# A change to a kernel

A Trainium2 kernel in raw Bass. Each change is traced through the code before it is run; then its result is given, and at the end why.

## The inputs

From the reference program:

~~~python
D_MODEL = 1024
BATCH = 1
SEQ = 512
DEPTH = 1
CHUNK = 64
ROPE_THETA = 10000.0
RMS_EPS = 1e-6
NEG_INF = -1e30
A_HEADS = 8
A_HEAD_DIM = 64
A_WIDTH = A_HEADS * A_HEAD_DIM
IDX_HEADS = 8
IDX_DIM = 64
IDX_ROPE_DIM = 32
TOPK_MAX = 256
SPARSE_Q_BLOCK = 32
B_HEADS = 8
B_NOPE_DIM = 64
B_ROPE_DIM = 32
B_QK_DIM = B_NOPE_DIM + B_ROPE_DIM
B_V_DIM = 64
B_WIDTH = B_HEADS * B_V_DIM
Q_LORA = 384
KV_LORA = 256
DENSE_Q_BLOCK = 128
D_MIX = A_WIDTH + B_WIDTH
IN_SPLITS = (A_WIDTH, A_WIDTH, A_WIDTH, A_WIDTH, IDX_HEADS * IDX_DIM, IDX_DIM, IDX_HEADS,
             Q_LORA, KV_LORA, B_ROPE_DIM, B_WIDTH)
D_IN = 4 * A_WIDTH + IDX_HEADS * IDX_DIM + IDX_DIM + IDX_HEADS + Q_LORA + KV_LORA + B_ROPE_DIM + B_WIDTH
DEPTH_2 = 4
N_MIXERS = 3
BLOCK = 128
N_BUCKETS = 32
MAX_DISTANCE = 128
N_BIAS_CH = 16
DA_HEADS = 8
DA_QK_DIM = 64
DA_V_DIM = 2 * DA_QK_DIM
SB_HEADS = 16
SB_DIM = D_MODEL // SB_HEADS
SW_Q_HEADS = 16
SW_KV_HEADS = 4
SW_DIM = 64
SW_WINDOW = 128
D_FF = 2752
def setup_inputs(seed=0):
    out = dict(first_inputs(seed))
    for name, value in second_inputs(seed + 1).items():
        if name != "x":
            out[name + "_2"] = value
    return out
def setup_inputs(seed=0):
    import zlib
    import numpy as np
    out = dict(_drawn_inputs(seed))
    spreads = {}
    factors = {'norm_gain': 3.956,
     'a_q_norm': 8.0,
     'a_k_norm': 8.0,
     'b_q_latent_norm': 8.0,
     'b_kv_latent_norm': 8.0,
     'b_q_norm': 8.0,
     'b_k_norm': 8.0,
     'sw_sinks_2': 64.0,
     'rel_bias_2': 2.798,
     'attn_norm_2': 8.0,
     'ffn_norm_2': 8.0,
     'da_lambda_2': 8.0,
     'da_subln_2': 8.0,
     'sw_w_qkv_2': 5.435,
     'ffn_conv_b_2': 8.0}
    for name, (base, spread) in spreads.items():
        noise = np.random.default_rng([zlib.crc32(name.encode()), seed]).standard_normal(out[name].shape)
        drawn = base * np.exp(spread * noise) if base else spread * noise
        out[name] = __import__('jax').numpy.asarray(drawn.astype(out[name].dtype))
    for name, factor in factors.items():
        out[name] = (out[name] * factor).astype(out[name].dtype)
    return out
~~~

## The kernel

This version passes the check below. Parts that the changes do not touch are left out, as marked.

~~~python
from contextlib import ExitStack
from itertools import chain as joined
import math
import numpy as np
import concourse.bass as bass
from concourse import mybir
F32 = mybir.dt.float32
F32R = mybir.dt.float32r
ALU = mybir.AluOpType
ACT = mybir.ActivationFunctionType
AX = mybir.AxisListType
P = 128
S = 512
D = 1024
KT = D // P
TT = S // P
CHUNK = 64
EPS = 1e-6
# ... lines 19 to 26 left out
N_LAYERS = 4
# ... lines 28 to 30 left out
DOWN_K = (8, 8, 6)
UP_PIECES = F_TILES
DOWN_PIECES = 4 * len(DOWN_K)
N_CH = 16
# ... lines 35 to 41 stand in the diff
BAND_OFF = (0, 128, 384, 640)
CAUSAL_W = [P * (i + 1) for i in range(TT)]
TURN_BASE = (0, 512, 1024, 896)
CAUSAL_TURN = [[(BLOCK_OFF[i] + P * k, TURN_BASE[k] + P * (i - k)) for k in range(i + 1)] for i in range(TT)]
BAND = [(P * max(i - 1, 0), P * min(i + 1, 2)) for i in range(TT)]
# ... lines 47 to 52 left out
C_FFN = C_ATTN + N_LAYERS * KT
C_FINAL = C_FFN + N_LAYERS * KT
C_SUBLN = C_FINAL + KT
# ... lines 56 to 71 left out
    def at(self, name, k):
        return self.base.get(name, 0) + k
# ... lines 74 to 78 left out
PAIRS_B = B_HEADS // 2
# ... lines 80 to 85 left out
def pair_units():
# ... lines 87 to 91 left out
    return {u: n for n, u in enumerate(order)}
# ... lines 93 to 99 left out
    return range(done, done + table[unit])
ROOTS = {"q_latent": (0, 0, TT), "q_b": (1, 0, 32), "kv_latent": (2, 32, TT), "k_b": (3, 32, 32),
         "k_a": (4, 0, 32), "q_a": (5, 32, 32)}
# ... lines 103 to 108 stand in the diff
V_UNIT = [6 * g + 5 for g in range(TILES // 2)]
WINDOW_Q_UNIT = [2, 3] + [t + 4 for t in range(2, TILES)]
WINDOW_V_UNIT = 5
# ... lines 112 to 115 left out
def plan_stages():
    def residual(parts):
        return {"piece": 4 * parts, "unit_ready": 8, "unit_taken": 8, "part_used": 4 * (parts - 1),
# ... lines 119 to 125 stand in the diff
        n = len(PIECES_OF[mixer])
        t = {"piece": n, "pu_ready": 2 * n, "pu_taken": 2 * n, "su_ready": 8 * TILES, "su_taken": 8 * TILES,
             "r_turned": 1, "rtok_ready": 1, "pv_done": TILES, "oh_ready": TILES, "ol_ready": TILES}
# ... lines 129 to 138 left out
    norm = {"sq_summed": 1, "var_ready": 1, "lnv_ready": 1, "rs_ready": 1, "newton": 2, "r_ready": 1}
    rtok = {"r_turned": 1, "rtok_ready": 1}
    plan = [("first", {"xh_ready": KT, "xl_ready": KT, "sq_ready": KT, "sq_added": KT - 1}),
# ... lines 142 to 154 left out
    for l in range(N_LAYERS):
        plan.append((f"norm_a{l}", norm))
        plan.append((f"mix{l}", mix(MIXER[l])))
        plan += [(f"w_o{l}", residual(1)),
                 (f"norm_f{l}", dict(norm)),
                 (f"up{l}", linear(UP_PIECES, 2 * UP_PIECES, conv_cols=UP_PIECES, tap2=2 * LAST + 1,
                                   tap1=2 * LAST + 1, tap0=2 * LAST + 1, val_moved=1, silu=UP_PIECES, hid=UP_PIECES,
# ... lines 162 to 168 stand in the diff
        for k, v in totals.items():
            at[k] = at.get(k, 0) + v
    return stages, piece_ends(stages)
def piece_ends(stages):
    ends = []
    for name, b in stages.items():
        for j in range(b.totals.get("piece", 0)):
            if name.startswith("mix"):
                ends.append(("pu_ready", b.at("pu_ready", 2 * j + 2)))
            elif name.startswith("down"):
                g, c = divmod(j, len(DOWN_K))
                last = c == len(DOWN_K) - 1
                if g == 3 and name == LAST_DOWN:
                    ends.append(("unit_ready", b.at("unit_ready", 9)))
                    continue
                ends.append(("unit_ready", b.at("unit_ready", 2 * g + 2)) if last else
# ... lines 185 to 199 left out
def project_bank(m, unit):
    return m.turn[:, 512 * (unit - 2):512 * (unit - 1)] if unit in (2, 3) else m.ring[unit % 2][:]
def index_banks(m):
    return [m.turn[:, 0:512], m.turn[:, 512:1024], m.turn[:, 1024:1536], m.out[:]]
class Memory:
    def __init__(self, nc, ctx):
# ... lines 206 to 213 left out
        self.cols = self.keep("cols", [P, N_COLS])
# ... lines 215 to 217 left out
        self.var = self.keep("var", [P, S])
        self.rtok = self.keep("rtok", [P, TT])
        self.eps = self.keep("eps", [P, 1])
# ... lines 221 to 312 left out
        self.sp = [self.at(f"sp{i}", [P, PACKED], o + 69632 + 5120 * i) for i in range(2)]
# ... lines 314 to 330 left out
        self.turn = psum("turn", 1536)
# ... lines 332 to 339 left out
    def at(self, name, shape, offset, dt=F32):
        self.place[name] = offset
        return self.nc.alloc_sbuf_tensor_at(name, shape, dt, offset=offset)
# ... lines 343 to 349 left out
def three_passes(pe, out, w_hi, w_lo, x_hi, x_lo, first, last, weights_stationary=True):
# ... lines 351 to 354 left out
        ins = pe.matmul(out, stationary, moving, start=first and n == 0, stop=last and n == 2)
    return ins
def tensor_program(pe, m, st, plan):
# ... lines 358 to 374 left out
        for half in range(2):
# ... lines 376 to 382 left out
        for half in range(2):
# ... lines 384 to 390 left out
        for half in range(2):
# ... lines 392 to 396 left out
    def token_group(slot, t, k, out):
        w = slice(k * 256, (k + 1) * 256)
        tok = slice(t * P, (t + 1) * P)
# ... lines 400 to 404 left out
        for half in range(2):
# ... lines 406 to 412 left out
    def square_sum(nb):
        pe.wait_ge(m["sq_added"], nb.at("sq_added", 0))
        pe.matmul(m.out[:], m.ones[:], m.var[:], start=True, stop=True).then_inc(m["sq_summed"], 1)
    def bias_diagonals(b):
        for lo, n in ((0, 512), (512, TOEP - 512)):
            ins = pe.matmul(m.turn[0:N_CH, lo:lo + n], m.relb[:], m.onehot[:, lo:lo + n], start=True, stop=True)
        ins.then_inc(m["diag_made"], 1)
    def turn_r(b):
        pe.wait_ge(m["r_ready"], b.at("r_ready", 0))
# ... lines 422 to 469 left out
    def expand_unit(b, n, j, t, lo, cols, width, tiles, sums):
        wait_unit_free(b, n)
        slot, tok = b.slot("piece", j, SLOTS), slice(t * P, (t + 1) * P)
# ... lines 473 to 483 left out
    def heads(b):
        for j in range(6):
            wait_piece(b, j)
            slot, c = b.slot("piece", j, SLOTS), j % 2
            for t in range(TT):
                unit, tok = 2 * (j - c) + t, slice(t * P, (t + 1) * P)
# ... lines 490 to 511 left out
    def expand_q(b):
# ... lines 513 to 518 left out
        sums = latent_sums(m.ring[b.slot("unit_ready", 3, 4)][:, 384:388], (2, 3, 4))
# ... lines 520 to 528 left out
    def expand_kv(b):
# ... lines 530 to 533 left out
        sums = latent_sums(m.out, (0, 1))
        for n in range(KV_UNITS):
            expand_unit(b, n, 0, n // 2, 512 * (n % 2), 512, 1024, [(0, 0), (1, 1)], sums)
    def attn(b, ob):
        work = Work(first_out(ob, b))
# ... lines 539 to 562 left out
        def turn(p, j):
            pe.wait_ge(m["at_ready"], b.at("at_ready", 2 * p + j))
            pe.wait_ge(m[("normed", "normed_1")[j]], b.at(("normed", "normed_1")[j], TT * (p + 1)))
            turn_blocks(m.e_1[p % 2][j], [x for i in range(TT) for x in CAUSAL_TURN[i]]).then_inc(m["turned"], 1)
# ... lines 567 to 580 left out
        for half in range(2):
# ... lines 582 to 585 left out
        for s in range(PAIRS + 2):
# ... lines 587 to 596 left out
            elif s == PAIRS:
                work.fill(5)
            if 1 <= s < PAIRS + 1:
                turn(s - 1, 1)
            if s == PAIRS:
                work.fill(6)
        work.finish()
# ... lines 604 to 622 left out
    def residual(b, xs_of, parts, first=0, groups=4):
        split = "ol_ready" if len(parts) == 1 else "hl_ready"
        tiles = sum(parts)
        for g in range(first, groups):
            for c, nk in enumerate(parts):
# ... lines 628 to 630 left out
                for half in range(2):
# ... lines 632 to 634 left out
                    for k in range(nk):
                        w = slice(k * 256 + half * P, k * 256 + (half + 1) * P)
                        kk = sum(parts[:c]) + k
                        if g == 0 and half == 0:
                            pe.wait_ge(m[split], b.at(split, kk + 1 - tiles))
# ... lines 640 to 649 left out
    def last_features(b, nb):
        def part(unit, c, half, tok):
            slot = b.slot("piece", 3 * len(DOWN_K) + c, SLOTS)
            out = m.ring[b.slot("unit_ready", unit, 4)][:, 0:tok.stop - tok.start]
            if c == 0:
                wait_unit_free(b, unit)
            for k in range(DOWN_K[c]):
                w = slice(k * 256 + half * P, k * 256 + (half + 1) * P)
                kk = sum(DOWN_K[:c]) + k
                if kk == LAST:
                    pe.matmul(out, m.whi[slot][:, w], m.hh[:, LAST, tok], start=False, stop=False)
                    pe.matmul(out, m.wlo[slot][:, w], m.hh[:, LAST, tok], start=False,
                              stop=True).then_inc(m["unit_ready"], 1)
                else:
                    three_passes(pe, out, m.whi[slot][:, w], m.wlo[slot][:, w], m.hh[:, kk, tok], m.hl[:, kk, tok],
                                 kk == 0, False)
                yield
        for c in range(len(DOWN_K)):
            wait_piece(b, 3 * len(DOWN_K) + c)
            for _ in part(6, c, 0, slice(0, S)):
                pass
            for _ in part(7, c, 1, TOKENS[0]):
# ... lines 672 to 678 stand in the diff
        tok = TOKENS[half]
        pe.wait_ge(m["sq_added"], b.at("sq_added", KT - 1 + half))
        if half == 1:
            pe.wait_ge(m["var_ready"], nb.at("var_ready", 1))
        pe.matmul(m.out[:, tok], m.ones[:], m.var[:, tok], start=True, stop=True).then_inc(m["sq_summed"], 1)
    def project(b, mixer, nb):
        yield from first_piece(b, nb, "pu_ready")
        for p, kind in list(enumerate(PIECES_OF[mixer]))[1:]:
# ... lines 687 to 730 left out
    def score_pair(b, t, i, qs, ks, lo, n):
        for j in range(2):
# ... lines 733 to 737 left out
            part = slice(64 * j, 64 * j + 64)
            pe.matmul(m.ring[2 + j][:, 0:n], qs[part, i * P:(i + 1) * P], ks[part, lo:lo + n],
                      start=True, stop=True).then_inc(m["su_ready"], 1)
    def turn_blocks(src, places):
        for at, to in places:
            ins = pe.transpose(m.turn[:, to:to + P], src[:, at:at + P], m.ident[:])
        return ins
    class Work:
        def __init__(self, *parts):
            self.quanta, self.done = joined(*parts), 0
        def fill(self, n):
            for _ in range(n):
                next(self.quanta, None)
            self.done += n
        def fill_to(self, n):
            self.fill(max(0, n - self.done))
# ... lines 754 to 756 left out
    def mix_diff(b, nb, ob):
        work, starts = Work(project(b, "diff", nb), early_out(ob, b, m.ol)), STARTS["diff"]
        def turn(h):
            pe.wait_ge(m["at_ready"], b.at("at_ready", h))
            if h == 0:
                pe.wait_ge(m["pu_taken"], b.at("pu_taken", 4))
            for i in range(TT):
                pe.wait_ge(m["normed"], b.at("normed", TT * h + i + 1))
                ins = turn_blocks(m.e[h % 2][0], CAUSAL_TURN[i])
            ins.then_inc(m["turned"], 1)
# ... lines 767 to 778 left out
        for t in range(TILES):
            work.fill_to(starts[t])
            pe.wait_ge(m["pu_taken"], b.at("pu_taken", K_UNIT[t] + 1))
# ... lines 782 to 793 stand in the diff
        work.fill(5)
        squares(TILES - 1)
        work.finish()
    def mix_stick(b, nb, ob):
        work, starts = Work(project(b, "stick", nb), early_out(ob, b, m.ol)), STARTS["stick"]
        def turn(h):
            pe.wait_ge(m["arg_ready"], b.at("arg_ready", h + 1))
            pe.wait_ge(m["at_ready"], b.at("at_ready", h))
            if h == 0:
                pe.wait_ge(m["pu_taken"], b.at("pu_taken", 4))
            turn_blocks(m.z[h % 4], [x for i in range(TT) for x in CAUSAL_TURN[i]]).then_inc(m["turned"], 1)
# ... lines 805 to 813 left out
                                    m.aT_s[j][:, at:at + S - kk * P], start=kk == 0, stop=kk == TT - 1)
            ins.then_inc(m["pv_done"], 1)
# ... lines 816 to 831 stand in the diff
        work, starts = Work(project(b, "window", nb), early_out(ob, b, m.ol)), STARTS["window"]
        def turn(h):
            pe.wait_ge(m["at_ready"], b.at("at_ready", h))
            pe.wait_ge(m["normed"], b.at("normed", TT * (h + 1)))
            if h == 0:
                pe.wait_ge(m["pu_taken"], b.at("pu_taken", 4))
            turn_blocks(m.e_w[h % 4], [x for i in range(TT) for x in BAND_TURN[i]]).then_inc(m["turned"], 1)
# ... lines 839 to 849 left out
        for t in range(TILES + 2):
            if t < TILES:
                work.fill_to(starts[t])
                pe.wait_ge(m["pu_taken"], b.at("pu_taken", WINDOW_Q_UNIT[t] + 1))
                for i in range(TT):
                    lo, n = BAND[i]
                    score_pair(b, t, i, m.qt[t % 2], m.kd[:, t // 2, :], lo, n)
                    work.fill(1)
            elif t == TILES:
                work.fill(4)
# ... lines 860 to 865 stand in the diff
                work.fill(2 if t < TILES else 3)
        work.finish()
    def up(b, nb):
        for _ in first_piece(b, nb, "unit_ready"):
# ... lines 870 to 875 left out
        for k in range(KT):
            w = slice(k * P, (k + 1) * P)
# ... lines 878 to 880 left out
    for name in plan:
        b = st[name]
# ... lines 883 to 897 left out
        elif name == "attn":
            attn(b, st["w_out"])
        elif name == "w_out":
            residual(b, lambda k: (m.o1h[(k + 4) % KT][:], m.o1l[(k + 4) % KT][:]), (KT,), 2)
        elif name.startswith("mix"):
            run = {"diff": mix_diff, "stick": mix_stick, "window": mix_window}[MIXER[int(name[-1])]]
            run(b, st[f"norm_a{name[-1]}"], st[f"w_o{name[-1]}"])
        elif name.startswith("w_o"):
            residual(b, lambda k: (m.oh[:, k, :], m.ol[:, k, :]), (KT,), 2)
        elif name.startswith("up"):
            up(b, st[f"norm_f{name[-1]}"])
        elif name.startswith("down"):
            last = name == LAST_DOWN
            residual(b, lambda k: (m.hh[:, k, :], m.hl[:, k, :]), DOWN_K, groups=3 if last else 4)
            if last:
                last_features(b, st["norm_last"])
def pool_program(pool, m, st, n_pieces):
    b = st["attn"]
    by_vector = vector_pieces(st)
# ... lines 917 to 921 left out
    for p in range(1, n_pieces):
# ... lines 923 to 925 left out
        if p in by_vector:
            continue
        slot = p % SLOTS
        pool.wait_ge(m["hi_done"], p)
        for q in range(4):
            part = slice(512 * q, 512 * q + 512)
# ... lines 932 to 942 stand in the diff
        sp.dma_start(m.h[:, 2 * q:2 * q + 2, :], d["x"][:, 2 * q:2 * q + 2, :]).then_inc(m[f"x_landed{q}"], 16)
        sp.dma_start(m.raw[0][:, 512 * q:512 * q + 512],
                     d["pieces"][0][:, 512 * q:512 * q + 512]).then_inc(m[f"first_landed{q}"], 16)
    for slot in range(1, SLOTS):
        sp.dma_start(m.raw[slot][:], d["pieces"][slot]).then_inc(m[f"raw{slot}"], 16)
    sp.dma_start(m.cols[:, KT:N_COLS], d["cols"][:, KT:N_COLS]).then_inc(m["cols_landed"], 16)
    spread = lambda t, n: bass.AP(tensor=t.tensor, offset=0, ap=[[0, P], [1, n]])
    sp.dma_start(m.ident[:], d["ident"]).then_inc(m["consts"], 16)
    sp.dma_start(m.onehot[:], d["onehot"]).then_inc(m["consts"], 16)
    sp.dma_start(m.relb[:], d["relb"]).then_inc(m["consts"], 16)
    sp.dma_start(m.rows[:], spread(d["rows"], N_ROWS)).then_inc(m["consts"], 16)
    rows2 = d["rows2"]
    sp.dma_start(m.sinks[:], bass.AP(tensor=rows2.tensor, offset=0, ap=[[0, P], [1, N_CH]])).then_inc(m["consts"], 16)
    sp.dma_start(rearranged(m.lam_in, "p a b c -> p (a b c)"),
                 bass.AP(tensor=rows2.tensor, offset=N_CH, ap=[[0, P], [1, 512]])).then_inc(m["consts"], 16)
    sp.dma_start(m.trig_a[:], d["trig_a"]).then_inc(m["consts"], 16)
    sp.dma_start(m.trig_b[:], d["trig_b"]).then_inc(m["consts"], 16)
    sp.dma_start(m.chunk[:], d["chunk"]).then_inc(m["consts"], 16)
    for p in range(SLOTS, len(ends)):
        signal, count = ends[p - SLOTS]
        sp.wait_ge(m[signal], count)
        sp.dma_start(m.raw[p % SLOTS][:], d["pieces"][p]).then_inc(m[f"raw{p % SLOTS}"], 16)
    finish(sp)
N_CONSTS = 9 * 16
def scalar_program(act, m, d, st, plan, n_pieces, out):
    def split_hi(b, j):
# ... lines 969 to 972 left out
        act.activation(m.whi[p % SLOTS][:], m.raw[p % SLOTS][:], ACT.Copy).then_inc(m["hi_done"], 1)
    def split_x(b, k, gain):
        act.activation(m.xh[:, k, :], m.h[:, k, :], ACT.Copy,
                       scale=m.cols[:, gain + k:gain + k + 1]).then_inc(m["xh_ready"], 1)
    def square(b, k):
        if k >= 3:
            act.wait_ge(m["sq_added"], b.at("sq_added", k - 2))
        dst = m.var[:] if k == 0 else m.sq[:, k % 2, :]
        act.activation(dst, m.h[:, k, :], ACT.Square).then_inc(m["sq_ready"], 1)
    def first(b):
        act.preload_act_table_set("natural_log_exp_and_others")
        act.wait_ge(m["gain_landed"], 16)
        for k in range(KT):
            if k % 2 == 0:
                q = k // 2
                part = slice(512 * q, 512 * q + 512)
                act.wait_ge(m[f"first_landed{q}"], 16)
                act.activation(m.whi[0][:, part], m.raw[0][:, part], ACT.Copy).then_inc(m["first_hi"], 1)
# ... lines 991 to 997 left out
    def norm(b):
        act.wait_ge(m["var_ready"], b.at("var_ready", 1))
        act.activation(m.y[:], m.var[:], ACT.Ln).then_inc(m["lnv_ready"], 1)
        act.wait_ge(m["lnv_ready"], b.at("lnv_ready", 1))
        act.activation(m.y[:], m.y[:], ACT.Exp, scale=-0.5).then_inc(m["rs_ready"], 1)
    def small_rsqrt(name):
        n, at, groups = ROOTS[name]
        y = m.ssy[:, at:at + groups]
        act.wait_ge(m["ssv_ready"], n + 1)
        act.activation(y, m.ssv[:, at:at + groups], ACT.Ln).then_inc(m["ssl_ready"], 1)
        act.wait_ge(m["ssl_ready"], n + 1)
        act.activation(y, y, ACT.Exp, scale=-0.5).then_inc(m["ssy_ready"], 1)
# ... lines 1010 to 1018 left out
    def latent_tile(b, u, k):
        gain = m.cols[:, C_LATENT + k:C_LATENT + k + 1]
        act.wait_ge(m["unit_ready"], b.at("unit_ready", u + 1))
        unit = m.ring[b.slot("unit_ready", u, 4)]
        act.activation(m.ct_h[k][:], unit[:], ACT.Copy, scale=gain).then_inc(m["ct_hi"], 1)
# ... lines 1024 to 1062 left out
    def expand_q(b):
# ... lines 1064 to 1066 left out
        for n in range(UQ_UNITS):
            j, t = divmod(n, TT)
            act.wait_ge(m["unit_ready"], b.at("unit_ready", n + 1))
            act.activation(m.q_b[:, 4 * j:4 * j + 4, t, :],
                           m.ring[b.slot("unit_ready", n, 4)][:, 0:384].rearrange("p (h c) -> p h c", c=B_QK),
                           ACT.Copy, scale=m.latent_scale[:, 1, t:t + 1]).then_inc(m["unit_taken"], 1)
# ... lines 1073 to 1081 left out
    def expand_kv(b):
# ... lines 1083 to 1085 left out
        for n in range(KV_UNITS):
            t, half = divmod(n, 2)
            scale = m.latent_scale[:, 0, t:t + 1]
# ... lines 1089 to 1091 left out
            act.activation(m.v_b[:, t, 256 * half:256 * half + 256].rearrange("p (h c) -> p h c", c=64),
                           unit[:, :, B_NOPE:128], ACT.Copy, scale=scale).then_inc(m["unit_taken"], 1)
# ... lines 1094 to 1110 left out
    def heads(b):
        def take(u):
            x, t = (m.k_a, m.q_a, m.v_a)[u // 4], u % 4
            act.wait_ge(m["unit_ready"], b.at("unit_ready", u + 1))
            act.activation(x[:, t], m.ring[b.slot("unit_ready", u, 4)][:].rearrange("p (f c) -> p f c", c=P), ACT.Copy,
                           scale=m.rtok[:, t:t + 1]).then_inc(m["unit_taken"], 1)
# ... lines 1117 to 1146 left out
    def attn(b):
# ... lines 1148 to 1153 left out
        def take_turned(p, j):
# ... lines 1155 to 1157 left out
            act.activation(m.at_1[j][:], m.turn[:, 0:PACKED], ACT.Copy).then_inc(m["at_ready"], 1)
        def out_high(p):
            act.wait_ge(m["o_taken"], b.at("o_taken", p + 1))
            act.activation(m.o1h[(p + 4) % 8][:], m.ot[p % 2][:], ACT.Copy).then_inc(m["oh_ready"], 1)
# ... lines 1162 to 1183 left out
    def tile_exps(b, t, i, e, widths, offs):
        for j in range(2):
            act.wait_ge(m["su_taken"], b.at("su_taken", 8 * t + 2 * i + j + 1))
            row = e(j)[:, offs[i]:offs[i] + widths[i]]
            act.activation(row, row, ACT.Exp, bias=m.nmax[:, t % 2, j, i:i + 1], scale=-1.0,
                           accum_out=m.lsum[:, t % 2, j, i:i + 1]).then_inc(m["exped"], 1)
    def mix_diff(b, layer):
        scale = 1.0 - lambda_init(layer)
# ... lines 1192 to 1195 left out
        for t in range(TILES + 2):
            hi_at(b, "diff", t, 0)
            if 1 <= t < TILES + 1:
# ... lines 1199 to 1201 left out
                act.activation(m.aT[(t - 1) % 2][:], m.turn[:, 0:PACKED], ACT.Copy).then_inc(m["at_ready"], 1)
            if 2 <= t:
                h = t - 2
                act.wait_ge(m["on_ready"], b.at("on_ready", h + 1))
                act.activation(m.oh[:, h, :], m.od[h % 3][:], ACT.Copy, scale=scale).then_inc(m["oh_ready"], 1)
# ... lines 1207 to 1219 left out
            if 1 <= t < TILES + 1:
                h = t - 1
                act.wait_ge(m["ov_ready"], b.at("ov_ready", h + 1))
                act.activation(m.ov[h % 2][:], m.ov[h % 2][:], ACT.Ln).then_inc(m["oln_ready"], 1)
                act.wait_ge(m["oln_ready"], b.at("oln_ready", h + 1))
                act.activation(m.ov[h % 2][:], m.ov[h % 2][:], ACT.Exp, scale=-0.5).then_inc(m["ors_ready"], 1)
    def take_out(b, t):
        act.wait_ge(m["pv_done"], b.at("pv_done", t + 1))
        act.activation(m.oh[:, t, :], m.out[:], ACT.Copy).then_inc(m["oh_ready"], 1)
    def mix_stick(b):
        act.dma_start(m.strict[:], d["strict"]).then_inc(m["strict_landed"], 16)
        split_hi(b, 2)
        def softplus(h):
            t, j = divmod(h, 2)
            sp = m.sp[j][:]
# ... lines 1235 to 1237 left out
            act.activation(sp, m.z[h % 4][:], ACT.Abs).then_inc(m["absed"], 1)
            act.wait_ge(m["absed"], b.at("absed", h + 1))
            act.activation(sp, sp, ACT.Exp, scale=-1.0).then_inc(m["expabs"], 1)
            act.wait_ge(m["expabs"], b.at("expabs", h + 1))
            act.activation(sp, sp, ACT.Ln, bias=1.0).then_inc(m["lned"], 1)
# ... lines 1243 to 1246 left out
        def weights(h):
            act.wait_ge(m["turned"], b.at("turned", h + 1))
            if h >= 2:
                act.wait_ge(m["pv_done"], b.at("pv_done", h // 2))
            act.activation(m.aT_s[h % 2][:], m.turn[:, 0:PACKED], ACT.Exp).then_inc(m["at_ready"], 1)
        for t in range(TILES + 1):
            hi_at(b, "stick", t, 0)
            if t >= 1:
                above_zero(2 * t - 1)
                weights(2 * t - 2)
# ... lines 1257 to 1267 stand in the diff
    def mix_window(b):
        for q in range(4):
# ... lines 1270 to 1274 left out
        def weights(h):
            act.wait_ge(m["turned"], b.at("turned", h + 1))
            if h >= 2:
                act.wait_ge(m["pv_done"], b.at("pv_done", h // 2))
            act.activation(m.at_w[h % 2][:], m.turn[:, 0:896], ACT.Copy).then_inc(m["at_ready"], 1)
        for t in range(TILES + 2):
            hi_at(b, "window", t, 0)
            if t < TILES:
                for i in range(TT):
                    tile_exps(b, t, i, lambda j: m.e_w[2 * (t % 2) + j], BAND_W, BAND_OFF)
                for j in range(2):
                    act.activation(m.lsink[:, t % 2, j, :], m.nmax[:, t % 2, j, :], ACT.Exp,
                                   bias=m.sinks[:, 2 * t + j:2 * t + j + 1]).then_inc(m["sunk"], 1)
# ... lines 1288 to 1290 left out
            if 1 <= t < TILES + 1:
                weights(2 * t - 2)
                weights(2 * t - 1)
            hi_at(b, "window", t, 2)
    def residual(b, parts, gain, mixer=False):
        if parts > 1:
            act.preload_act_table_set("natural_log_exp_and_others")
        for g in range(4):
# ... lines 1299 to 1301 left out
            for k in (2 * g, 2 * g + 1):
# ... lines 1303 to 1306 left out
                elif k == KT - 1:
                    last_end(b, st["norm_last"], st["final"])
                else:
                    square(b, k)
                    act.activation(m.h[:, k, :], m.h[:, k, :], ACT.Copy,
                                   scale=m.cols[:, C_FINAL + k:C_FINAL + k + 1]).then_inc(m["gained"], 1)
    def last_end(b, nb, fb):
        k = KT - 1
        for half, tok in enumerate(TOKENS):
# ... lines 1316 to 1328 stand in the diff
            split_hi(b, t + 2)
            act.wait_ge(m["conv_cols"], b.at("conv_cols", t + 1))
            cols, taps = m.conv[t % 2], m.taps[t % 2]
            rows = HALF if t == LAST else P
            for g in range(1 if t == LAST else 2):
                act.wait_ge(m["unit_taken"], b.at("unit_taken", 2 * t + (2 if t == LAST else g + 1)))
                act.activation(taps[g][:], m.u[g][:], ACT.Identity, scale=cols[:, 4 * g + 2:4 * g + 3],
                               bias=cols[:, 4 * g + 3:4 * g + 4]).then_inc(m["tap2"], 1)
# ... lines 1337 to 1340 left out
    for name in plan:
        b = st[name]
# ... lines 1343 to 1345 left out
        elif name.startswith("norm") and name != "norm_last":
# ... lines 1347 to 1364 left out
def vector_program(dve, m, st, plan):
# ... lines 1366 to 1373 left out
    by_vector = vector_pieces(st)
    def chain(ins):
        own.done(ins)
        own.settle()
    def split_lo(b, k, gain):
        dve.wait_ge(m["xh_ready"], b.at("xh_ready", k + 1))
        dve.scalar_tensor_tensor(m.xl[:, k, :], m.h[:, k, :], m.cols[:, gain + k:gain + k + 1],
                                 m.xh[:, k, :].bitcast(F32), ALU.mult, ALU.subtract).then_inc(m["xl_ready"], 1)
    def add_square(b, k):
        dve.wait_ge(m["sq_ready"], b.at("sq_ready", k + 1))
        if k == 0:
            return
        if k >= 2:
            dve.wait_ge(m["sq_added"], b.at("sq_added", k - 1))
        dve.tensor_tensor(m.var[:], m.var[:], m.sq[:, k % 2, :], ALU.add).then_inc(m["sq_added"], 1)
# ... lines 1389 to 1392 left out
    def first(b):
        dve.memset(m.ones[:], 1.0).then_inc(m["set_up"], 1)
        for k in range(KT):
            if k % 2 == 0:
                part = slice(256 * k, 256 * k + 512)
# ... lines 1398 to 1404 left out
        chain(dve.tensor_tensor(m.lam_prod[:], m.lam_in[:, :, 0:4:2, :], m.lam_in[:, :, 1:4:2, :], ALU.mult))
        dve.tensor_reduce(m.lam_sum[:], rearranged(m.lam_prod, "p a b c -> p (a b) c"), AX.X,
                          ALU.add).then_inc(m["lam_sum"], 1)
    def bias_diagonals():
        dve.wait_ge(m["diag_made"], 1)
        dve.tensor_scalar(m.diag[:, 0:S], m.turn[0:N_CH, 0:S], -1.0, None, ALU.mult).then_inc(m["diag_ready"], 1)
# ... lines 1411 to 1420 left out
    def norm(b):
        dve.wait_ge(m["sq_summed"], b.at("sq_summed", 1))
        dve.tensor_scalar(m.var[:], m.out[:], 1.0 / D, EPS, ALU.mult, ALU.add).then_inc(m["var_ready"], 1)
        dve.wait_ge(m["rs_ready"], b.at("rs_ready", 1))
        dve.scalar_tensor_tensor(m.r[:], m.y[:], -0.5, m.var[:], ALU.mult, ALU.mult).then_inc(m["newton"], 1)
        dve.wait_ge(m["newton"], b.at("newton", 1))
        dve.tensor_tensor(m.r[:], m.r[:], m.y[:], ALU.mult).then_inc(m["newton"], 1)
        dve.wait_ge(m["newton"], b.at("newton", 2))
        dve.scalar_tensor_tensor(m.r[:], m.r[:], 1.5, m.y[:], ALU.add, ALU.mult).then_inc(m["r_ready"], 1)
        dve.wait_ge(m["r_ready"], b.at("r_ready", 1))
# ... lines 1431 to 1445 left out
        n, at, groups = ROOTS[name]
# ... lines 1447 to 1453 left out
        n, at, groups = ROOTS[name]
# ... lines 1455 to 1470 left out
        for table, at in zip(tables, gains):
# ... lines 1472 to 1480 left out
    def index_q(b):
# ... lines 1482 to 1490 left out
        dve.tensor_tensor(m.misc[:], m.ring[0][:, 0:TT * MISC].rearrange("p (t c) -> p t c", t=TT),
                          m.rtok[:].unsqueeze(2).broadcast_to([P, TT, MISC]), ALU.mult).then_inc(m["unit_taken"], 2)
# ... lines 1493 to 1502 left out
        dve.tensor_copy(m.k_b[:, :, :, B_NOPE:B_QK],
                        m.misc[:, :, 72:104].unsqueeze(1).broadcast_to([P, B_HEADS, TT, B_ROPE])).then_inc(m["kr_ready"], 1)
# ... lines 1505 to 1514 left out
    def latent_scale(name, summed, sums, x, width):
        at = ROOTS[name][1]
        var = m.ssv[:, at:at + TT]
# ... lines 1518 to 1520 left out
        dve.tensor_scalar(var, var, EPS, None, ALU.add).then_inc(m["ssv_ready"], 1)
# ... lines 1522 to 1550 left out
    def expand_q(b):
        sums = ring(b, 3)[:, 384:388]
# ... lines 1553 to 1601 left out
    def attn(b):
        def scores(p):
            for j, i in pair_scores(p):
# ... lines 1605 to 1607 left out
                bias = m.chunk[:, 3 * P - P * i:S] if p < PAIRS_B else m.mask[:, BLOCK_OFF[i]:BLOCK_OFF[i] + n]
# ... lines 1609 to 1612 left out
        def take_reciprocal(p, j):
            last = max(n for n, u in enumerate(pair_scores(p)) if u[0] == j)
            dve.wait_ge(m["exped"], b.at("exped", 8 * p + last + 1))
# ... lines 1616 to 1683 left out
    def mix_diff(b, layer):
        slot = MIXER[:layer].count("diff")
        scale = 1.0 - lambda_init(layer)
# ... lines 1687 to 1690 left out
        for t in range(TILES + 2):
# ... lines 1692 to 1711 left out
            if 2 <= t:
                h = t - 2
                dve.wait_ge(m["oh_ready"], b.at("oh_ready", h + 1))
                dve.scalar_tensor_tensor(m.ol[:, h, :], m.od[h % 3][:], scale, m.oh[:, h, :].bitcast(F32), ALU.mult,
# ... lines 1716 to 1731 left out
            if 1 <= t < TILES + 1:
# ... lines 1733 to 1736 left out
                dve.tensor_scalar(m.ov[h % 2][:], m.out[:], 1.0 / P, EPS, ALU.mult,
                                  ALU.add).then_inc(m["ov_ready"], 1)
                dve.wait_ge(m["ors_ready"], b.at("ors_ready", h + 1))
                dve.scalar_tensor_tensor(m.od[h % 3][:], m.od[h % 3][:], m.cols[:, C_SUBLN + slot:C_SUBLN + slot + 1],
# ... lines 1741 to 1743 left out
    def take_low(b, t):
        dve.wait_ge(m["oh_ready"], b.at("oh_ready", t + 1))
        dve.tensor_tensor(m.ol[:, t, :], m.out[:], m.oh[:, t, :].bitcast(F32), ALU.subtract).then_inc(m["ol_ready"], 1)
    def mix_stick(b):
# ... lines 1748 to 1750 left out
        def sums(h):
            z, sp = m.z[h % 4], m.sp[h % 2]
            dve.wait_ge(m["lned"], b.at("lned", h + 1))
            dve.wait_ge(m["above_ready"], b.at("above_ready", h + 1))
            for i in range(TT):
                at = slice(BLOCK_OFF[i], BLOCK_OFF[i] + CAUSAL_W[i])
                dve.tensor_tensor_scan(sp[:, at][:, ::-1], m.above[:, at][:, ::-1], sp[:, at][:, ::-1], 0.0,
                                       ALU.add, ALU.add).then_inc(m["scanned"], 1)
# ... lines 1759 to 1764 stand in the diff
                for i in range(TT):
                    for j in range(2):
                        u, n = 8 * t + 2 * i + j, CAUSAL_W[i]
                        dve.wait_ge(m["su_ready"], b.at("su_ready", u + 1))
                        dve.tensor_tensor(m.z[(2 * t + j) % 4][:, BLOCK_OFF[i]:BLOCK_OFF[i] + n], m.ring[2 + j][:, 0:n],
                                          m.strict[:, S - n:S], ALU.add).then_inc(m["su_taken"], 1)
# ... lines 1771 to 1782 stand in the diff
            if t < TILES - 2:
                take_qk_v(b, 3 * t + 4, 0.125)
    def mix_window(b):
        def take(unit):
# ... lines 1787 to 1794 left out
            else:
                dve.wait_ge(m["pu_ready"], b.at("pu_ready", unit + 1))
                for g in range(2):
                    src = slice(64 * g, 64 * g + 64)
# ... lines 1799 to 1821 left out
        for t in range(TILES + 2):
            if t < TILES:
                if t >= 2:
                    dve.wait_ge(m["turned"], b.at("turned", 2 * t - 2))
                for i in range(TT):
                    for j in range(2):
                        u, (lo, n) = 8 * t + 2 * i + j, BAND[i]
# ... lines 1829 to 1845 left out
            if 2 <= t:
                take_low(b, t - 2)
    def piece_low(p):
        slot = p % SLOTS
        dve.wait_ge(m["hi_done"], p)
# ... lines 1851 to 1856 stand in the diff
            if k >= 1:
                add_square(b, k - 1)
        k = KT - 1
        add_square(b, k - 1)
        for half, tok in enumerate(TOKENS):
            wait_unit(b, k + half)
            dve.tensor_tensor(m.h[:, k, tok], ring(b, k + half)[:, 0:S // 2], m.h[:, k, tok],
                              ALU.add).then_inc(m["unit_taken"], 1)
# ... lines 1865 to 1873 stand in the diff
            dve.tensor_tensor(r, r, y, ALU.mult).then_inc(m["newton"], 1)
# ... lines 1875 to 1888 stand in the diff
                wait_unit(b, k)
                dve.tensor_tensor(m.h[:, k, :], ring(b, k)[:], m.h[:, k, :], ALU.add).then_inc(m["unit_taken"], 1)
# ... lines 1891 to 1896 left out
    def conv_tap(b, n, g, y, shift, tap):
        cols = m.conv[n // 2 % 2]
        signal, before = (("tap1", "tap2"), ("tap0", "tap1"))[shift - 1]
        dve.wait_ge(m[before], b.at(before, n + 1))
        dve.scalar_tensor_tensor(y[:, shift:S], m.u[g][:, 0:S - shift], cols[:, tap:tap + 1], y[:, shift:S],
                                 ALU.mult, ALU.add).then_inc(m[signal], 1)
    def up(b, layer):
        for t in range(UP_PIECES):
            cols, taps = m.conv[t % 2], m.taps[t % 2]
            at = C_CONV + 8 * (F_TILES * layer + t)
            dve.wait_ge(m["unit_ready"], b.at("unit_ready", 2 * t + 1))
            dve.tensor_scalar(cols[:], m.cols[:, at:at + 8], 1.0, None, ALU.mult).then_inc(m["conv_cols"], 1)
# ... lines 1909 to 1927 left out
    def last_up(b, taps):
        n, low, high = 2 * LAST, slice(0, HALF), slice(HALF, P)
# ... lines 1930 to 1947 left out
    for name in plan:
        b = st[name]
# ... lines 1950 to 1952 left out
        elif name.startswith("norm") and name != "norm_last":
# ... lines 1954 to 1969 left out
        elif name.startswith("down"):
            if name == LAST_DOWN:
                last_residual(b, st["norm_last"])
            else:
                residual(b, C_ATTN + KT * (layer + 1))
def build(nc, d, out, stop=None):
# ... lines 1976 to 1985 left out
    with ExitStack() as ctx:
        m = Memory(nc, ctx)
        block = ctx.enter_context(nc.Block())
        def finish(sp):
            if plan[-1] != "final":
# ... lines 1991 to 2000 stand in the diff
        @block.gpsimd
        def _(pool):
# ... lines 2003 to 2026 left out
def mixer_pieces(mixer, w):
    if mixer == "window":
        q, k, v = (column_pieces(part) for part in np.split(w, [D, D + 256], axis=1))
# ... lines 2030 to 2037 left out
def weight_pieces(x):
# ... lines 2039 to 2041 left out
    rest = np.concatenate([c_q[:, 256:], k_i, w_i, k_r, np.zeros((D, 24), w.dtype)], axis=1)
# ... lines 2043 to 2053 left out
    for l in range(N_LAYERS):
# ... lines 2055 to 2062 left out
        for c in range(0, D, 256):
# ... lines 2064 to 2073 left out
def column_vectors(x):
    tiles = lambda v: v.reshape(-1, P).T
    parts = [tiles(x["norm_gain"][0])]
    parts += [tiles(x["attn_norm_2"][l]) for l in range(N_LAYERS)]
    parts += [tiles(x["ffn_norm_2"][l]) for l in range(N_LAYERS)]
    parts += [tiles(x["final_norm_2"]), tiles(x["da_subln_2"][0]), tiles(x["da_subln_2"][1])]
# ... lines 2080 to 2094 left out
    half = dims // 2
# ... lines 2096 to 2110 left out
    before = (i[None] < i[:, None]).astype(np.float32)
# ... lines 2112 to 2132 left out
~~~

## The check

Each version is built for the chip and then run in the instruction-level simulator with its race detector on. The run must end, and the outputs must be finite and agree with the reference within bounds. A version can fail by a data race, a semaphore race, a deadlock, NaN or inf, wrong values, a read of memory that it has not written, or a refusal by the build. The simulator fills memory that was never written with NaN and refuses most reads of bytes that still belong to an earlier tile.

## Change 1, to the kernel above

~~~diff
--- before.py
+++ after.py
@@ -35,7 +35,7 @@
 SLOTS = 3
 LAST_DOWN = f"down{N_LAYERS - 1}"
 TOKENS = (slice(0, S // 2), slice(S // 2, S))
-BY_POOL, BY_VECTOR = (0, 1, 2), (3, 4, 5, 6, 7)
+RESULT = (slice(0, 4), slice(4, 6), slice(6, 8))
 TOEP = 640
 BLOCK_OFF = (0, 128, 384, 768)
 PACKED = 1280
@@ -103,6 +103,7 @@
 TILES = KT
 QK_V = ("qk", "qk", "v") * 4
 PIECES_OF = {"diff": QK_V, "stick": QK_V, "window": ("k", "q", "v", "q", "q", "q")}
+SUMS_AHEAD = 2
 STARTS = {"diff": (24, 47, 70, 92, 115, 139, 163, 184), "stick": (24, 46, 68, 91, 115, 139, 163, 181),
           "window": (30, 44, 60, 68, 76, 84, 92, 100)}
 K_UNIT = [6 * (t // 2) + 2 * (t % 2) + 1 for t in range(TILES)]
@@ -119,7 +120,7 @@
                 "sq_ready": KT, "sq_added": KT - 1, "xh_ready": KT, "xl_ready": KT}
     def last_residual(parts):
         return {"piece": 4 * parts, "unit_ready": 9, "unit_taken": 9, "part_used": 3 * (parts - 1),
-                "sq_ready": KT + 1, "sq_added": KT, "gained": KT - 1}
+                "sq_ready": KT + 1, "sq_added": KT, "gained": KT + 1}
     def linear(pieces, units, **extra):
         return {"piece": pieces, "unit_ready": units, "unit_taken": units, **extra}
     def mix(mixer):
@@ -162,7 +163,7 @@
                                    hh_ready=UP_PIECES, hl_ready=UP_PIECES)),
                  (f"down{l}", (last_residual if l == N_LAYERS - 1 else residual)(len(DOWN_K)))]
     plan += [("norm_last", {name: 2 * n for name, n in norm.items()}),
-             ("final", {"out_ready": 2 * len(BY_VECTOR), "pool_out_ready": 2 * len(BY_POOL)})]
+             ("final", {"out_ready": 2 * len(RESULT)})]
     stages, at = {}, {}
     for name, totals in plan:
         stages[name] = Stage(dict(at), totals)
@@ -672,7 +673,7 @@
                 pass
         for c in range(len(DOWN_K)):
             for k, _ in enumerate(part(8, c, 1, TOKENS[1])):
-                if (c, k) == (0, 5):
+                if (c, k) == (0, 6):
                     half_sum(b, nb, 0)
         half_sum(b, nb, 1)
     def half_sum(b, nb, half):
@@ -782,12 +783,15 @@
             for i in range(TT):
                 score_pair(b, t, i, m.qt[t % 2], m.kt[t % 2], 0, CAUSAL_W[i])
                 work.fill(2)
+            last = t == TILES - 1
+            if last:
+                work.fill(2)
             if t >= 1:
                 pv(t - 1)
-            work.fill(6)
+            work.fill(4 if last else 6)
             if t >= 1:
                 squares(t - 1)
-            work.fill_to(starts[t + 1] - 2 if t < TILES - 1 else starts[t] + 22)
+            work.fill_to(starts[t] + 20 if last else starts[t + 1] - 2)
             turn(t)
         work.fill(4)
         pv(TILES - 1)
@@ -816,16 +820,19 @@
         for t in range(TILES + 1):
             if t < TILES:
                 work.fill_to(starts[t])
+                if t >= SUMS_AHEAD:
+                    turn(2 * t - 2)
                 pe.wait_ge(m["pu_taken"], b.at("pu_taken", K_UNIT[t] + 1))
                 for i in range(TT):
                     score_pair(b, t, i, m.qt[t % 2], m.kt[t % 2], 0, CAUSAL_W[i])
                     work.fill(1)
-                work.fill(10)
+                work.fill(12 if t >= SUMS_AHEAD else 10)
             if t >= 1:
-                turn(2 * t - 2)
-                work.fill(6 if t < TILES else 3)
+                if t < SUMS_AHEAD or t == TILES:
+                    turn(2 * t - 2)
+                    work.fill(6 if t < TILES else 3)
                 turn(2 * t - 1)
-                work.fill(3)
+                work.fill(7 if SUMS_AHEAD <= t < TILES else 3)
                 pv(t - 1)
         work.finish()
     def mix_window(b, nb, ob):
@@ -860,6 +867,8 @@
             if t >= 2:
                 pv(t - 2)
             if 1 <= t < TILES + 1:
+                if t == 1:
+                    work.fill(3)
                 turn(2 * t - 2)
                 work.fill(2)
                 turn(2 * t - 1)
@@ -932,11 +941,6 @@
             ins = pool.tensor_tensor(m.wlo[slot][:, part], m.raw[slot][:, part], m.whi[slot][:, part].bitcast(F32),
                                      ALU.subtract)
         ins.then_inc(m["lo_done"], 1)
-    pool.wait_ge(m["gained"], st[LAST_DOWN].at("gained", max(BY_POOL) + 1))
-    for half, tok in enumerate(TOKENS):
-        pool.wait_ge(m["r_ready"], st["norm_last"].at("r_ready", half + 1))
-        for k in BY_POOL:
-            pool.tensor_tensor(m.h[:, k, tok], m.h[:, k, tok], m.r[:, tok], ALU.mult).then_inc(m["pool_out_ready"], 1)
 def sync_program(sp, m, d, ends, finish):
     sp.dma_start(m.cols[:, 0:KT], d["cols"][:, 0:KT]).then_inc(m["gain_landed"], 16)
     for q in range(4):
@@ -1257,11 +1261,13 @@
             if t < TILES:
                 softplus(2 * t)
                 above_zero(2 * t)
-            if t >= 1:
+            if 1 <= t < SUMS_AHEAD:
                 weights(2 * t - 1)
             hi_at(b, "stick", t, 1)
             if t < TILES:
                 softplus(2 * t + 1)
+            if t >= SUMS_AHEAD:
+                weights(2 * t - 1)
             if t >= 1:
                 take_out(b, t - 1)
             hi_at(b, "stick", t, 2)
@@ -1316,13 +1322,14 @@
             act.wait_ge(m["unit_taken"], b.at("unit_taken", k + 1 + half))
             act.wait_ge(m["sq_added"], b.at("sq_added", k - 2))
             act.activation(m.sq[:, k % 2, tok], m.h[:, k, tok], ACT.Square).then_inc(m["sq_ready"], 1)
-            act.wait_ge(m["var_ready"], nb.at("var_ready", half + 1))
-            act.activation(m.y[:, tok], m.var[:, tok], ACT.Ln).then_inc(m["lnv_ready"], 1)
+            act.activation(m.h[:, k, tok], m.h[:, k, tok], ACT.Copy,
+                           scale=m.cols[:, C_FINAL + k:C_FINAL + k + 1]).then_inc(m["gained"], 1)
+            act.wait_ge(m["sq_summed"], nb.at("sq_summed", half + 1))
+            act.activation(m.y[:, tok], m.out[:, tok], ACT.Ln, bias=m.eps[:], scale=1.0 / D).then_inc(m["lnv_ready"], 1)
             act.wait_ge(m["lnv_ready"], nb.at("lnv_ready", half + 1))
             act.activation(m.y[:, tok], m.y[:, tok], ACT.Exp, scale=-0.5).then_inc(m["rs_ready"], 1)
-        for half, tok in enumerate(TOKENS):
-            act.wait_ge(m["pool_out_ready"], fb.at("pool_out_ready", (half + 1) * len(BY_POOL)))
-            act.dma_start(out[:, 0:len(BY_POOL), tok], m.h[:, 0:len(BY_POOL), tok]).then_inc(m["out_stored"], 16)
+        act.wait_ge(m["out_ready"], fb.at("out_ready", len(RESULT) + 2))
+        act.dma_start(out[:, RESULT[1], TOKENS[1]], m.h[:, RESULT[1], TOKENS[1]]).then_inc(m["out_stored"], 16)
     def up(b):
         act.preload_act_table_set("silu_and_others")
         for t in range(UP_PIECES):
@@ -1759,6 +1766,8 @@
             dve.wait_ge(m["scanned"], b.at("scanned", TT * h + TT))
             dve.tensor_tensor(z[:], z[:], sp[:], ALU.subtract).then_inc(m["arg_ready"], 1)
         for t in range(TILES + 2):
+            if SUMS_AHEAD <= t < TILES + 1:
+                sums(2 * t - 2)
             if t < TILES:
                 if t >= 2:
                     dve.wait_ge(m["turned"], b.at("turned", 2 * t - 2))
@@ -1771,12 +1780,11 @@
                 if t == TILES - 1:
                     take_qk_v(b, 3 * t + 1, 0.125)
                 take_qk_v(b, 3 * t + 2, 0.125)
-            if 2 <= t != TILES:
+            if 2 <= t:
                 take_low(b, t - 2)
+            if 1 <= t < SUMS_AHEAD:
+                sums(2 * t - 2)
             if 1 <= t < TILES + 1:
-                sums(2 * t - 2)
-                if t == TILES:
-                    take_low(b, t - 2)
                 sums(2 * t - 1)
             if t < TILES:
                 take_qk_v(b, 3 * t + 3, 0.125)
@@ -1851,6 +1859,7 @@
         dve.tensor_tensor(m.wlo[slot][:], m.raw[slot][:], m.whi[slot][:].bitcast(F32),
                           ALU.subtract).then_inc(m["own_lo"], 1)
     def last_residual(b, nb):
+        chain(dve.memset(m.eps[:], EPS))
         for k in range(KT - 1):
             wait_unit(b, k)
             dve.tensor_tensor(m.h[:, k, :], ring(b, k)[:], m.h[:, k, :], ALU.add).then_inc(m["unit_taken"], 1)
@@ -1865,9 +1874,10 @@
             dve.wait_ge(m["sq_ready"], b.at("sq_ready", k + half + 1))
             dve.wait_ge(m["sq_added"], b.at("sq_added", k - 1))
             dve.tensor_tensor(m.var[:, tok], m.var[:, tok], m.sq[:, k % 2, tok], ALU.add).then_inc(m["sq_added"], 1)
-            dve.wait_ge(m["sq_summed"], nb.at("sq_summed", half + 1))
+            dve.wait_ge(m["lnv_ready"], nb.at("lnv_ready", half + 1))
             dve.tensor_scalar(m.var[:, tok], m.out[:, tok], 1.0 / D, EPS, ALU.mult, ALU.add).then_inc(m["var_ready"], 1)
             y, r = m.y[:, tok], m.r[:, tok]
+            dve.wait_ge(m["var_ready"], nb.at("var_ready", half + 1))
             dve.wait_ge(m["rs_ready"], nb.at("rs_ready", half + 1))
             dve.scalar_tensor_tensor(r, y, -0.5, m.var[:, tok], ALU.mult, ALU.mult).then_inc(m["newton"], 1)
             dve.wait_ge(m["newton"], nb.at("newton", 2 * half + 1))
@@ -1875,14 +1885,11 @@
             dve.wait_ge(m["newton"], nb.at("newton", 2 * half + 2))
             dve.scalar_tensor_tensor(r, r, 1.5, y, ALU.add, ALU.mult).then_inc(m["r_ready"], 1)
             dve.wait_ge(m["r_ready"], nb.at("r_ready", half + 1))
-            dve.wait_ge(m["gained"], b.at("gained", KT - 1))
-            for t in BY_VECTOR:
-                if t == k:
-                    ins = dve.scalar_tensor_tensor(m.h[:, t, tok], m.h[:, t, tok], m.cols[:, C_FINAL + t:C_FINAL + t + 1],
-                                                   r, ALU.mult, ALU.mult)
-                else:
-                    ins = dve.tensor_tensor(m.h[:, t, tok], m.h[:, t, tok], r, ALU.mult)
-                ins.then_inc(m["out_ready"], 1)
+            dve.wait_ge(m["gained"], b.at("gained", KT + half))
+            for tiles in RESULT:
+                x = m.h[:, tiles, tok]
+                dve.tensor_tensor(x, x, r.unsqueeze(1).broadcast_to([P, tiles.stop - tiles.start, S // 2]),
+                                  ALU.mult).then_inc(m["out_ready"], 1)
     def residual(b, gain):
         for k in range(KT + 1):
             if k < KT:
@@ -1991,10 +1998,12 @@
                 return
             b = stages["final"]
             for half, tok in enumerate(TOKENS):
-                for lo, n in ((3, 2), (5, 2), (7, 1)):
-                    sp.wait_ge(m["out_ready"], b.at("out_ready", half * len(BY_VECTOR) + lo + n - 3))
-                    sp.dma_start(out[:, lo:lo + n, tok], m.h[:, lo:lo + n, tok]).then_inc(m["out_stored"], 16)
-            sp.wait_ge(m["out_stored"], 16 * 2 * 4)
+                for n, tiles in enumerate(RESULT):
+                    if (half, n) == (1, 1):
+                        continue
+                    sp.wait_ge(m["out_ready"], b.at("out_ready", half * len(RESULT) + n + 1))
+                    sp.dma_start(out[:, tiles, tok], m.h[:, tiles, tok]).then_inc(m["out_stored"], 16)
+            sp.wait_ge(m["out_stored"], 16 * 2 * len(RESULT))
         @block.sync
         def _(sp):
             sync_program(sp, m, d, ends, finish)
~~~

### Trace

1. Hunks in order.
 - Constants: `BY_POOL, BY_VECTOR` become `RESULT` (tiles 0-3, 4-5, 6-7); `SUMS_AHEAD = 2`.
 - Totals: `gained` 7→9; `out_ready` 6; `pool_out_ready` gone.
 - `last_features`: first half sum after k=6, not 5.
 - `mix_diff` PE: two quanta move before `pv(6)`; 204, not 206, before `turn(7)`.
 - `mix_stick` PE: `turn(2t-2)` before the scores for t=2..7; `m.turn`, `turned`.
 - `mix_window` PE: three quanta before `turn(0)`.
 - Pool: result multiply removed.
 - ACT stick: `weights(2t-1)` after `softplus(2t+1)`.
 - ACT tail: gain copy of tile 7, Ln from `m.out` with `m.eps`, one store.
 - DVE stick: `sums(2t-2)` moves to the top.
 - DVE tail: eps memset, new waits, broadcast multiply.
 - SP: five stores, 96 awaited.

2. Tail counts. `gained`: seven from k=0..6, two from `last_end`, total 9 = `KT + 1`. DVE waits `KT + half` = 8, then 9. ACT issues the increments in order, so 8 means tiles 0-6 and the first half of tile 7. `out_ready`: three per half. SP waits 1, 2, 3, 4, 6; ACT waits `len(RESULT) + 2` = 5, the tiles 4-5 multiply of the second half. Stores: 5 + 1 = 6, and 16*2*3 = 96. The six regions cover 8 tiles by 2 halves once each. Counts agree.

3. Who writes `m.eps`? It is already a `keep`, so there is no new space. `chain(dve.memset(m.eps[:], EPS))` settles before DVE's first add. ACT's Ln waits `sq_summed`, which PE raises after `sq_added` 7 from DVE, later than the memset. The write is ordered before the read. Earlier readers of eps, if any, are in left-out lines.

4. Can ACT and DVE meet on the bank of `m.out`? The Trainium skill's PSUM page says two engines on one bank and quadrant collide, reads included. ACT's Ln waits `sq_summed` half+1 and raises `lnv_ready`; DVE waits `lnv_ready` half+1 before its `tensor_scalar` on `m.out`. PE's second half sum waits `var_ready` 1, raised by that DVE read. The chain is PE, ACT, DVE, PE, ACT, DVE. The second matmul has `start=True`, which clears bits, not the first half's data, already consumed anyway. No overlap.

5. Other tail hazards.
 - DVE overwrites `m.var[:, tok]` after `lnv_ready`, hence after the matmul that read it.
 - It used to learn through `rs_ready` that its own var write had landed; ACT no longer reads var, and the new `var_ready` wait replaces that.
 - `m.y`: Ln, wait on `lnv_ready`, Exp, `rs_ready`, then DVE.
 - ACT's in-place gain copy follows its Square, as tiles 0-6 do, and `sq` keeps the ungained square.
 - For the second half the add to tile 7 precedes `unit_taken` 9, which ACT awaits.
 - DVE's first multiply covers tokens 0-255 while ACT gains tile 7 in tokens 256-511; the bytes are disjoint.

 Arithmetic: y = (out/D + EPS)^-0.5, and var keeps the same expression for the Newton step. Gain is applied once to every tile.

6. Does the tail cycle? PE's `part(8, 0)` yields k=0..7, so (0, 6) occurs. Its half sum needs `sq_added` 7, from unit 7, complete before unit 8 started. ACT half 0 needs only that sum; DVE half 0 needs `gained` 8, raised before ACT's wait on the sum. ACT's store wait of 5 comes after all its contributions. It ends.

7. New operand: `r.unsqueeze(1).broadcast_to([P, n, 256])` against `m.h[:, tiles, tok]`, shape [P, n, 256] with n = 4, 2, 2. Both are SBUF fp32 at partition 0, in place with identical input and output patterns. `m.misc` already uses unsqueeze(1). Ln takes a PSUM input and a [P, 1] bias, legal on ScalarE. Pool's removed waits guarded only its own multiplies.

8. Stick, trip t=1: DVE writes tile 1's z, then `sums(0)`, `sums(1)`; PE does `turn(0)`, `turn(1)`, `pv(0)`; ACT keeps its old order. Trip t=2:
 - DVE top: `sums(2)` needs `lned` 3 and `above_ready` 3, from ACT's trip 1.
 - PE: `turn(2)` needs `arg_ready` 3 and `at_ready` 2 (`weights(1)`, ACT trip 1), then scores 2.
 - DVE: `turned` 2, then writes z[0], z[1], the buffers of heads 0 and 1; `turn(2)` reads z[2]. No clash.
 - DVE: `take_low(0)` needs `oh_ready` 1, ACT trip 1; then `sums(3)` after ACT's `above_zero(3)`.
 - ACT: `weights(2)`, `softplus(4)`, `above_zero(4)`, `softplus(5)`, `weights(3)` (`turned` 4), `take_out(1)`.
 - PE: `turn(3)`, `pv(1)`.

 No trip waits on a later one.

9. Does moving `turn(2t-2)` earlier starve DVE? Before `sums(2)` DVE took units through 3*1+4 = 7; PE's passing wait `pu_taken` `K_UNIT[2] + 1` = 8 stood after the same `fill_to(68)`, so unit 7 was already issued. At t=6 the last taken is 19 = K_UNIT[6]; at t=7, 21 = K_UNIT[7]. `take_qk_v(3t+2)` precedes `sums(2t-1)`, whose turn now comes after 16 quanta; earlier the same take had to be met by 14. Satisfied.

10. Last trips. t=8: PE takes the `t == TILES` branch and does `turn(14)`, `turn(15)`, `pv(7)`. DVE does `sums(14)`, `take_low(6)`, `sums(15)`; t=9 gives `take_low(7)`. ACT does `weights(14)`, `weights(15)`, `take_out(7)`. Each head occurs once.

11. Does `softplus(2t+1)` now overwrite `m.sp[1]` while `sums(2t-1)` reads it? Formerly `weights(2t-1)` stood before it and implied `arg_ready` 2t. Now the guard must be in softplus's left-out three lines, or come from `above_zero(2t)`, whose body is left out too. A wait on the new scores plus a conditional wait on `arg_ready` would fill three lines, but they are not printed. This stays open. `aT_s[1]` is still guarded by `pv_done` inside `weights`.

12. `hi_at(stick, t, 1)` now precedes `weights(2t-1)`. PE reaches `turn(2t-1)` and seven quanta beyond without it, about starts[t+1], so a split there would stall only if its slot freed later than that. The table is left out; pieces three slots apart make that unlikely.

13. Diff t=7: 184+8+2, `pv(6)`, +4, `squares(6)`, then 204. Only two quanta pass `pv(6)`, and V's wait there is met by more finished work. Their piece and `ol` waits are in left-out lines. Window t=1: 44+4+3, `turn(0)`, still below starts[2] = 60; DVE's takes at t=1 do not wait on `turned`, which it awaits from t=2. Both hold on the printed lines.

14. Nothing certain fails. The riskiest new access is ACT's Ln on `m.out` beside DVE's read of the same bank; `dve.wait_ge(m["lnv_ready"], nb.at("lnv_ready", half + 1))` closes it. The residue is the unprinted `m.sp[1]` guard (a race) and unprinted schedules (a deadlock). The forecast is a pass.

Verdict before the run: it passes the check (chance of passing: 83 in 100).

### Result

The version passed the check. It also gave the right result on a Trainium2 chip.

## Why change 1 passed

A near version failed with a data race:

~~~text
RaceCondition: Single-core race (core 0)
READ(var_65) without proper synchronization with prior op WRITE(var_65) which is DVE instruction #2550, but this READ is only synchronized with DVE instructions through #2549.
Prior Instruction I-9219 : DVE TensorScalarPtr wait:S[lnv_ready]>=10 out=[dt.float32@var_65_set:[[512, 128], [1, 256]]] in=[dt.float32@out_set:[[512, 128], [1, 256]], 0.0009765625, 0.000001] op0=AluOpType.mult reverse0=False op1=AluOpType.add reverse1=False apply_transpose=False is_tensor_scalar_addr=False is_scalar_tensor_tensor=False is_tensor_tensor_scan=False negate_second_output=False  update:S[var_ready]++1
[cut]
~~~

From that version to this one:

~~~diff
--- before.py
+++ after.py
@@ -1878,4 +1878,5 @@
             dve.tensor_scalar(m.var[:, tok], m.out[:, tok], 1.0 / D, EPS, ALU.mult, ALU.add).then_inc(m["var_ready"], 1)
             y, r = m.y[:, tok], m.r[:, tok]
+            dve.wait_ge(m["var_ready"], nb.at("var_ready", half + 1))
             dve.wait_ge(m["rs_ready"], nb.at("rs_ready", half + 1))
             dve.scalar_tensor_tensor(r, y, -0.5, m.var[:, tok], ALU.mult, ALU.mult).then_inc(m["newton"], 1)
~~~

The easiest place to break was the Newton step on `m.var`. DVE writes `m.var[:, tok]` with a `tensor_scalar` and reads it back in `dve.scalar_tensor_tensor(r, y, -0.5, m.var[:, tok], ...)`.

In the kernel before change 1, ACT waited on `var_ready` and took its Ln from `m.var`, so `rs_ready` also told DVE that its own write had landed. Now the Ln reads `m.out`, and DVE waits for `lnv_ready` before it writes `m.var`. `rs_ready` therefore no longer depends on that write. The added `dve.wait_ge(m["var_ready"], nb.at("var_ready", half + 1))` restores the order.

The near version lacks only that line. Its message names the `var` write as DVE instruction #2550 (I-9219, waiting on `lnv_ready`, updating `var_ready`) and a read synchronized only through #2549. The reader's line is cut; it is likely the `scalar_tensor_tensor`.

The deciding rule is on the Trainium skill's VectorE page and the message agrees: the DRAIN after a Vector instruction does not make a same-engine read-after-write safe, and a semaphore does. The near version on a chip: not run. This version gave the right result there.

The trace in hindsight. The forecast was right. Step 5 decided it: it saw that `rs_ready` had carried the news of DVE's own `var` write, and that "the new `var_ready` wait replaces that". Step 14 instead ranked the `m.out` bank as the riskiest place; step 4 closes that with the `lnv_ready` and `var_ready` waits.

Step 11 left the `m.sp[1]` guard open because the start of `softplus` is left out; the passing run with the race detector showed no race there. Step 12 rested on a guess about `hi_at` slots, and step 13 partly on left-out lines; the run ended, so no deadlock arose in either. Step 3's possible earlier readers of `m.eps` also raised no race.

To carry over. When a change makes another engine stop reading a buffer, check whether that engine's wait was also what ordered the writing VectorE instruction before VectorE's own later read of the buffer, since program order there does not.
